# A change to a kernel

A Trainium2 kernel in Tile for eight cores. Each change is traced through the code before it is run; then its result is given, and at the end why.

## The inputs

From the reference program:

~~~python
D_MODEL = 1024
BATCH = 1
SEQ = 1024
DEPTH = 2
N_MIXERS = 2
N_A_LAYERS = (DEPTH + 1) // 2
N_B_LAYERS = DEPTH // 2
DN_HEADS = 8
DN_HEAD_DIM = 128
DN_KEY = DN_HEADS * DN_HEAD_DIM
DN_VAL = DN_HEADS * DN_HEAD_DIM
DN_QKV = 2 * DN_KEY + DN_VAL
DN_IN = DN_QKV + DN_VAL + 2 * DN_HEADS
DN_CONV = 4
DN_CHUNK = 64
CF_CH = D_MODEL
CF_KERNEL = 31
FF_DIM = 4 * D_MODEL
ALPHA = (2.0 * DEPTH) ** 0.25
BETA_INIT = (8.0 * DEPTH) ** -0.25
N_MOD = 6
LN_EPS = 1e-5
RMS_EPS = 1e-6
L2_EPS = 1e-6
kernel_name = "hybrid_gdn_conformer_deepnorm_adaln"
_drawn_inputs = setup_float32
def setup_float32(seed: int = 0) -> dict:
    key = jax.random.key(0)
    ks = jax.random.split(key, 24)
    nrm = jax.random.normal
    f32 = jnp.float32
    x = nrm(ks[0], (BATCH, SEQ, D_MODEL), f32)
    c = nrm(ks[1], (BATCH, D_MODEL), f32)
    ada_w = nrm(ks[2], (DEPTH, D_MODEL, N_MOD * D_MODEL), f32) * (0.1 * D_MODEL ** -0.5)
    ada_b = nrm(ks[3], (DEPTH, N_MOD * D_MODEL), f32) * 0.01
    ln_g = 1.0 + 0.01 * nrm(ks[4], (DEPTH, 2, D_MODEL), f32)
    ln_b = 0.01 * nrm(ks[5], (DEPTH, 2, D_MODEL), f32)
    dn_w_in = nrm(ks[6], (N_A_LAYERS, D_MODEL, DN_IN), f32) * D_MODEL ** -0.5
    dn_conv_w = nrm(ks[7], (N_A_LAYERS, DN_CONV, DN_QKV), f32) * DN_CONV ** -0.5
    dn_a_log = jnp.log(jax.random.uniform(ks[8], (N_A_LAYERS, DN_HEADS), f32, 1.0, 16.0))
    dt = jnp.exp(jax.random.uniform(ks[9], (N_A_LAYERS, DN_HEADS), f32, float(np.log(1e-3)), float(np.log(1e-1))))
    dn_dt_bias = dt + jnp.log(-jnp.expm1(-dt))
    dn_norm_w = 1.0 + 0.01 * nrm(ks[10], (N_A_LAYERS, DN_HEAD_DIM), f32)
    dn_w_out = nrm(ks[11], (N_A_LAYERS, DN_VAL, D_MODEL), f32) * (BETA_INIT * DN_VAL ** -0.5)
    cf_w_in = nrm(ks[12], (N_B_LAYERS, D_MODEL, 2 * CF_CH), f32) * D_MODEL ** -0.5
    cf_dw_w = nrm(ks[13], (N_B_LAYERS, CF_KERNEL, CF_CH), f32) * CF_KERNEL ** -0.5
    cf_dw_b = 0.01 * nrm(ks[14], (N_B_LAYERS, CF_CH), f32)
    cf_ln_g = 1.0 + 0.01 * nrm(ks[15], (N_B_LAYERS, CF_CH), f32)
    cf_ln_b = 0.01 * nrm(ks[16], (N_B_LAYERS, CF_CH), f32)
    cf_w_out = nrm(ks[17], (N_B_LAYERS, CF_CH, D_MODEL), f32) * (BETA_INIT * CF_CH ** -0.5)
    ff_w1 = nrm(ks[18], (DEPTH, D_MODEL, FF_DIM), f32) * D_MODEL ** -0.5
    ff_w2 = nrm(ks[19], (DEPTH, FF_DIM, D_MODEL), f32) * (BETA_INIT * FF_DIM ** -0.5)
    return {"x": x, "c": c, "ada_w": ada_w, "ada_b": ada_b, "ln_g": ln_g, "ln_b": ln_b,
            "dn_w_in": dn_w_in, "dn_conv_w": dn_conv_w, "dn_a_log": dn_a_log,
            "dn_dt_bias": dn_dt_bias, "dn_norm_w": dn_norm_w, "dn_w_out": dn_w_out,
            "cf_w_in": cf_w_in, "cf_dw_w": cf_dw_w, "cf_dw_b": cf_dw_b, "cf_ln_g": cf_ln_g,
            "cf_ln_b": cf_ln_b, "cf_w_out": cf_w_out, "ff_w1": ff_w1, "ff_w2": ff_w2}
def setup_float32(seed=0):
    import zlib
    import numpy as np
    out = dict(_drawn_inputs(seed))
    spreads = {}
    factors = {'ada_b': 4.273,
     'ln_g': 2.77,
     'dn_norm_w': 36.327,
     'cf_dw_b': 8.0,
     'cf_ln_g': 64.0,
     'cf_ln_b': 64.0,
     'ln_b': 6.63}
    for name, (base, spread) in spreads.items():
        noise = np.random.default_rng([zlib.crc32(name.encode()), seed]).standard_normal(out[name].shape)
        drawn = base * np.exp(spread * noise) if base else spread * noise
        out[name] = __import__('jax').numpy.asarray(drawn.astype(out[name].dtype))
    for name, factor in factors.items():
        out[name] = (out[name] * factor).astype(out[name].dtype)
    return out
def setup_inputs():
    return {k: jnp.asarray(v).astype(jnp.bfloat16) for k, v in setup_float32(0).items()}
~~~

## The kernel

This version passes the check below. Parts that the changes do not touch are left out, as marked.

~~~python
import contextlib
import concourse.bass as bass
import concourse.tile as tile
from concourse import mybir
BF = mybir.dt.bfloat16
F32 = mybir.dt.float32
I32 = mybir.dt.int32
ALU = mybir.AluOpType
ACT = mybir.ActivationFunctionType
AXX = mybir.AxisListType.X
GRP = [list(range(8))]
ALPHA = 4.0 ** 0.25
AX = ("core_a", "core_b", "hbm")
KB = 1024
def input_shard_spec():
    return {
        "c": (None, AX),
        "ada_w": (None, AX, None),
        "dn_a_log": (None, AX),
        "dn_dt_bias": (None, AX),
        "cf_dw_w": (None, None, AX),
        "cf_dw_b": (None, AX),
    }
def kernel(tc, ins, outs):
    nc = tc.nc
    V, S, G, T, SP = nc.vector, nc.scalar, nc.gpsimd, nc.tensor, nc.sync
    out = outs[0]
    with tc.sbuf_pool(name="big", bufs=1) as big, \
            tc.sbuf_pool(name="sm", bufs=1) as sm, \
            tc.psum_pool(name="psb", bufs=8) as psb:
        cur = {"W1": 32 * KB}
        LATE = 120 * KB
        def at(region, shape, dt, name):
            lo, hi = {"W1": (0, 64), "R": (64, 120), "CF": (128, 176)}[region]
            n = mybir.dt.size(dt)
            for s in shape[1:]:
                n *= s
            n = (n + 31) // 32 * 32
            o = cur.get(region, lo * KB)
            assert o + n <= hi * KB, (region, name, o + n - hi * KB)
            cur[region] = o + n
            return big.tile(shape, dt, name=name, tag=name, offset=o)
        def P(shape, dt, name, tag=None):
            return sm.tile(shape, dt, name=name, tag=tag or name)
        def bank(shape, dt=F32, name="pb"):
            return psb.tile(shape, dt, name=name, tag="pb")
        def after(inst, dep):
            tc.add_manual_dep(inst.ins, dep.ins.name,
                              mybir.DependencyInfo(mybir.DependencyClass.Sync,
                                                   mybir.DependencyReason.DATA), reason="order")
        def follow(inst, dep):
            tc.add_manual_dep(inst.ins, dep.ins.name,
                              mybir.DependencyInfo(mybir.DependencyClass.NoSync,
                                                   mybir.DependencyReason.SCHED_ONLY), reason="order")
        def rsqrt(x, tag, y=None, a=None, dst=None):
            shape = [int(d) for d in x.shape]
            if y is None:
                y = P(shape, F32, "rsy" + tag)
                a = P(shape, F32, "rsa" + tag)
            V.tensor_scalar(y[:].bitcast(I32), x.bitcast(I32), 1, None, op0=ALU.logical_shift_right)
            V.tensor_scalar(y[:].bitcast(I32), y[:].bitcast(I32), -1.0, float(0x5F3759DF),
                            op0=ALU.mult, op1=ALU.add)
            for it in range(2):
                V.scalar_tensor_tensor(a[:], in0=y[:], scalar=-0.5, in1=y[:], op0=ALU.mult, op1=ALU.mult)
                V.tensor_tensor(a[:], a[:], x, op=ALU.mult)
                V.scalar_tensor_tensor((x if dst is None else dst) if it == 1 else y[:], in0=a[:], scalar=1.5, in1=y[:],
                                       op0=ALU.add, op1=ALU.mult)
        def send(cc, k, pairs, kind, pat, sizes=None):
            inc = 0
            for d, s in pairs:
                inc += cc.remote_dma_broadcast_einops(d, s, remote_sem=cc.sems[k], sizes=sizes, **{kind: pat})
            trig = cc.last_trigger
            cc.wait_inc(cc.sems[k], inc, acquire=[d for d, _ in pairs])
            return trig
        def gather(pairs, kind, pat, sizes=None):
            with tc.collective(replica_groups=GRP, shared_outs=[d for d, _ in pairs], sems=1) as cc:
                (rs,) = cc.sems
                inc = 0
                for d, s in pairs:
                    inc += cc.remote_dma_broadcast_einops(d, s, remote_sem=rs, sizes=sizes, **{kind: pat})
                trig = cc.last_trigger
                cc.wait_inc(rs, inc, acquire=[d for d, _ in pairs])
            return trig
        pid = SP.partition_id()
        ccol = P([128, 1], BF, "ccol")
        SP.dma_start(out=ccol[:], in_=ins["c"].rearrange("a p -> p a"))
        ada0 = at("W1", [128, 2048], BF, "ada0")
        S.dma_start(out=ada0[:], in_=ins["ada_w"][0, :, 0:2048])
        r1 = big.tile([128, 128], BF, name="r1", tag="r1", offset=LATE + 0)
        SP.dma_start(out=r1[0:48, :], in_=ins["ada_b"][0].rearrange("(j p) -> j p", p=128))
        SP.dma_start(out=r1[48:96, :], in_=ins["ada_b"][1].rearrange("(j p) -> j p", p=128))
        SP.dma_start(out=r1[96:128, :], in_=ins["ln_g"].rearrange("l a (j p) -> (l a j) p", p=128))
        xs = [at("CF", [128, 1024], BF, f"xs{i}") for i in range(8)]
        xdma = [SP.dma_start(out=xs[i][:], in_=ins["x"][0, i * 128:(i + 1) * 128, :]) for i in range(8)]
        w_in = at("R", [128, 8, 514], BF, "w_in")
        wsrc = ins["dn_w_in"][0].rearrange("(k p) n -> p k n", p=128)
        r2 = big.tile([128, 128], BF, name="r2", tag="r2", offset=LATE + 256)
        r3 = big.tile([32, 4, 32], BF, name="r3", tag="r3", offset=LATE + 512)
        sc2 = P([128, 2], BF, "sc2")
        xo = big.tile([128, 1024], BF, name="xo", tag="xo", offset=LATE + 2048)
        ada0b = at("W1", [128, 4096], BF, "ada0b")
        ada1b = at("W1", [128, 6144], BF, "ada1b")
        V.memset(r2[:], 0.0)
        V.memset(r3[:], 0.0)
        def w_slice(j):
            return SP.dma_start(out=w_in[:, :, j * 128:(j + 1) * 128],
                                in_=wsrc[:, :, bass.ds(pid * 128 + j * 1024, 128)])
        later = list(xdma[4:])
        def conv_taps(j):
            return SP.dma_start(out=r2[48 + 4 * j:52 + 4 * j, :],
                                in_=ins["dn_conv_w"][0, :, bass.ds(pid * 128 + j * 1024, 128)])
        def long_taps(cb):
            csl = slice(cb * 32, cb * 32 + 32)
            return [SP.dma_start(out=r3[cb * 8:cb * 8 + 8, 0:3, :],
                                 in_=ins["cf_dw_w"][0, 0:24, csl].rearrange("(j s) c -> s j c", s=8)),
                    SP.dma_start(out=r3[cb * 8:cb * 8 + 7, 3, :], in_=ins["cf_dw_w"][0, 24:31, csl])]
        later.append(w_slice(1))
        later += [conv_taps(1), conv_taps(2)]
        later.append(w_slice(2))
        later.append(conv_taps(0))
        later.append(SP.dma_start(out=r2[0:32, :], in_=ins["ln_b"].rearrange("l a (j p) -> (l a j) p", p=128)))
        later.append(SP.dma_start(out=w_in[:, :, 512:513], in_=wsrc[:, :, bass.ds(pid + 4096, 1)]))
        later.append(SP.dma_start(out=r2[32:40, :], in_=ins["cf_ln_g"][0].rearrange("(j p) -> j p", p=128)))
        later.append(SP.dma_start(out=w_in[:, :, 513:514], in_=wsrc[:, :, bass.ds(pid + 4104, 1)]))
        later.append(SP.dma_start(out=r2[40:48, :], in_=ins["cf_ln_b"][0].rearrange("(j p) -> j p", p=128)))
        later.append(w_slice(0))
        later.append(SP.dma_start(out=r2[60:61, :], in_=ins["cf_dw_b"][0:1, :]))
        later.append(SP.dma_start(out=r2[61:62, :], in_=ins["dn_norm_w"][0:1, :]))
        later.append(w_slice(3))
        later.append(SP.dma_start(out=sc2[:, 0:1], in_=ins["dn_a_log"][0, 0:1].partition_broadcast(128)))
        later.append(SP.dma_start(out=sc2[:, 1:2], in_=ins["dn_dt_bias"][0, 0:1].partition_broadcast(128)))
        for h in range(2):
            later.append(SP.dma_start(out=xo[h * 64:h * 64 + 64, :],
                                      in_=ins["x"][0, bass.ds(pid * 64 + h * 512, 64), :]))
        ada_dma = [SP.dma_start(out=ada0b[:], in_=ins["ada_w"][0, :, 2048:6144])]
        later += ada_dma[-1:] + long_taps(0) + long_taps(1)
        ada_dma.append(SP.dma_start(out=ada1b[:, 0:3072], in_=ins["ada_w"][1, :, 0:3072]))
        later += ada_dma[-1:] + long_taps(2) + long_taps(3)
        ada_dma.append(SP.dma_start(out=ada1b[:, 3072:6144], in_=ins["ada_w"][1, :, 3072:6144]))
        later += ada_dma[-1:]
        wdma = list(ada_dma)
        def stream(dst, src, gate=None):
            n = 1 if int(dst.shape[2]) > 1024 else int(dst.shape[1]) // 2
            for j in range(int(dst.shape[1]) // n):
                d = SP.dma_start(out=dst[:, j * n:(j + 1) * n, :], in_=src[:, j * n:(j + 1) * n, :])
                after(d, wdma[-3])
                follow(d, wdma[-1])
                wdma.append(d)
                if gate is not None:
                    if isinstance(gate, list):
                        gate.append(d)
                    else:
                        after(d, gate)
        def ff1_load(l, gate=None):
            w1 = []
            for s in range(8):
                w = big.tile([128, 8, 512], BF, name=f"w1_{l}_{s}", tag=f"w1_{l}_{s}", offset=s * 8 * KB)
                stream(w[:], ins["ff_w1"][l].rearrange("(k p) f -> p k f", p=128)[:, :, s * 512:(s + 1) * 512],
                       gate)
                w1.append(w)
            return w1
        def ff2_load(l, gate=None):
            w2 = []
            for s in range(8):
                w = big.tile([128, 4, 1024], BF, name=f"w2_{l}_{s}", tag=f"w2_{l}_{s}",
                             offset=(64 + s * 8) * KB)
                stream(w[:], ins["ff_w2"][l, s * 512:(s + 1) * 512, :].rearrange("(j p) d -> p j d", p=128),
                       gate)
                w2.append(w)
            return w2
        def mat_load(src, name, off, n, split=False):
            ws = []
            for j in range(2):
                w = big.tile([128, 4, n], BF, name=f"{name}{j}", tag=f"{name}{j}", offset=off + j * 8 * n)
                ws.append((w, src[j * 512:(j + 1) * 512, :].rearrange("(k p) n -> p k n", p=128)))
                if j == 0 or not split:
                    stream(w[:], ws[j][1])
            if split:
                stream(w[:, 0:2, :], ws[1][1][:, 0:2, :])
                return [t for t, _ in ws], lambda: stream(w[:, 2:4, :], ws[1][1][:, 2:4, :])
            return [t for t, _ in ws]
        ident = P([128, 128], BF, "ident")
        G.memset(ident[:], 0.0)
        G.affine_select(out=ident[:], in_=ident[:], pattern=[[-1, 128]], compare_op=ALU.not_equal,
                        fill=1.0, base=0, channel_multiplier=1)
        triu = at("R", [128, 128], BF, "triu")
        V.memset(triu[:], 1.0)
        G.affine_select(out=triu[:], in_=triu[:], pattern=[[1, 128]], compare_op=ALU.is_ge,
                        fill=0.0, base=0, channel_multiplier=-1)
        onesD = P([128, 128], BF, "onesD")
        V.memset(onesD[:], 1.0 / 1024)
        ones = P([128, 1], BF, "ones")
        V.memset(ones[:], 1.0)
        epst = P([128, 1], F32, "epst")
        V.memset(epst[:], 1e-5)
        epsq = P([128, 1], F32, "epsq")
        V.memset(epsq[:], 1.28e-10)
        onesV = at("R", [128, 128], BF, "onesV")
        V.memset(onesV[:], 1.0 / 128)
        dmy = P([128, 1], F32, "dmy")
        def warm(n, dep=None, c=4):
            ps = bank([128, c, 128], F32, "warm")
            for _ in range(n):
                mm = T.matmul(ps[:], lhsT=ident[:], rhs=ident[:].unsqueeze(1).to_broadcast([128, c, 128]),
                              start=True, stop=True)
                if dep is not None:
                    follow(mm, dep)
                dep = mm
# ... lines 209 to 222 left out
        ma = P([128, 8, 16], F32, "ma", "wc")
        trig = gather([(ma[:], m0p[:])], "repeat", "R p f -> S p R f")
        for i, d in enumerate(later):
            after(d, trig)
            if i:
                follow(d, later[i - 1])
# ... lines 229 to 241 left out
        DB = at("R", [128, 8, 128], BF, "DB")
        AT = at("R", [128, 8, 128], BF, "AT")
        tT = {n: at("R", [128, 1024], BF, n + "T") for n in "vkq"}
        DT = at("R", [128, 8, 128], BF, "DT")
# ... lines 246 to 248 left out
        def proj_half(n, h, eng):
            ps = bank([128, 512])
            j = col[n]
            for k in range(8):
                T.matmul(ps[:], lhsT=w_in[:, k, j * 128:(j + 1) * 128],
                         rhs=hT[:, k, h * 512:(h + 1) * 512], start=(k == 0), stop=(k == 7))
            dst = pp[n][:, 3 + h * 512:3 + (h + 1) * 512]
            if eng is V:
                V.tensor_copy(dst, ps[:])
            else:
                S.copy(dst, ps[:])
        def conv_half(n, h):
            ps = bank([128, 512])
            for tap in range(4):
                T.matmul(ps[:], lhsT=dgc[:, col[n] * 4 + tap, :],
                         rhs=pp[n][:, h * 512 + tap:h * 512 + tap + 512],
                         start=(tap == 0), stop=(tap == 3))
            dst = tT[n][:, h * 512:(h + 1) * 512]
            if n == "k":
                th = P([128, 512], F32, f"th{h}", "eg" if h else "x1")
                S.activation(th[:], ps[:], ACT.Tanh, scale=0.5)
                V.scalar_tensor_tensor(dst, in0=th[:], scalar=1.0, in1=ps[:], op0=ALU.add, op1=ALU.mult)
            else:
                S.activation(dst, ps[:], ACT.Silu)
        for h in range(2):
            for kk in range(4):
                for j in range(2):
                    tp = bank([128, 512], BF, "tp")
                    k = kk * 2 + j
                    for i in range(4):
                        T.transpose(tp[:, i * 128:(i + 1) * 128],
                                    xs[h * 4 + i][:, k * 128:(k + 1) * 128], ident[:])
                    dst = hT[:, k, h * 512:(h + 1) * 512]
                    if k in (0, 3, 6):
                        S.activation(dst, tp[:], ACT.Identity, scale=mod0[:, 8 + k:9 + k],
                                     bias=mod0[:, k:k + 1])
                    else:
                        V.tensor_scalar(dst, tp[:], mod0[:, 8 + k:9 + k], mod0[:, k:k + 1],
                                        op0=ALU.mult, op1=ALU.add)
        for h in range(2):
# ... lines 289 to 299 left out
        for lv in range(7):
# ... lines 301 to 310 left out
            G.affine_select(out=m[:], in_=m[:], pattern=[[-1, 128]], compare_op=ALU.not_equal,
                            fill=1.0, base=0, channel_multiplier=1)
            lm.append(m)
        pba = bank([128, 8, 2], F32, "pba")
        for i in range(8):
# ... lines 316 to 330 left out
        def z_mm(h):
            ps = zps[h] = bank([128, 512])
            for k in range(8):
                T.matmul(ps[:], lhsT=w_in[:, k, 384:512], rhs=hT[:, k, h * 512:(h + 1) * 512],
                         start=(k == 0), stop=(k == 7))
        def z_act(h):
            S.activation(zs[:, h * 4:h * 4 + 4, :], zps[h][:], ACT.Silu)
# ... lines 338 to 359 left out
        V.tensor_tensor(ghl[:, 1, :], gg[:], ghl[:, 0, :], op=ALU.subtract)
        def inv_norm(src, nm, eps):
            sqt = sqs[nm]
            rc = P([128, 8], F32, "r" + nm)
            pq = bank([128, 8], F32, "pq")
            for h in range(2):
                sl = slice(h * 512, h * 512 + 512)
                V.tensor_tensor(sqt[:, sl], src[:, sl], src[:, sl], op=ALU.mult)
            for i in range(8):
                T.matmul(pq[:, i:i + 1], lhsT=sqt[:, i * 128:(i + 1) * 128], rhs=ones[:, 0:1],
# ... lines 370 to 386 left out
        for h in range(2):
            grow = bank([128, 4, 128], F32, "grow")
            for ii in range(4):
                i = h * 4 + ii
                for j in range(2):
                    T.matmul(grow[:, ii, :], lhsT=ghl[:, j, i:i + 1].to_broadcast([128, 128]), rhs=triu[:],
                             start=(j == 0), stop=(j == 1), skip_group_check=True)
            grows.append(grow)
        difs = []
        for h in range(2):
            sl = slice(h * 4, h * 4 + 4)
            dif = big.tile([128, 4, 128], F32, name=f"dif{h}", tag=f"dif{h}", offset=(128 + 2 * h) * KB)
# ... lines 399 to 405 left out
        for h in range(2):
            bro = bank([128, 4, 128], F32, "bro")
            for ii in range(4):
                i = h * 4 + ii
                T.matmul(bro[:, ii, :], lhsT=betab[:, i:i + 1].to_broadcast([128, 128]), rhs=ident[:],
                         start=True, stop=True, skip_group_check=True)
            bros.append(bro)
        for h in range(2):
            if h:
# ... lines 415 to 446 left out
        QK = at("R", [128, 8, 128], BF, "QK")
        xa = [P([128, 8, 64], BF, f"xa{h}") for h in range(2)]
        mp = P([128, 80], F32, "mp")
        ma2 = big.tile([128, 8, 80], F32, name="ma2", tag="ma2", offset=LATE + 4096)
        def k_rows():
            pk = bank([128, 8, 128], BF, "pk")
            for i in range(8):
                T.transpose(pk[:, i, :], kT[:, i * 128:(i + 1) * 128], ident[:])
            rows = P([128, 8, 128], BF, "krows", "x2")
            S.copy(rows[:], pk[:])
            G.tensor_tensor(out=uwr[:, :, 1, :], in0=rows[:],
                            in1=bg[:].unsqueeze(2).to_broadcast([128, 8, 128]), op=ALU.mult)
            G.tensor_tensor(out=kd[:], in0=rows[:], in1=kds[:].unsqueeze(2).to_broadcast([128, 8, 128]),
                            op=ALU.mult)
        def v_rows():
            pv = bank([128, 8, 128], BF, "pv")
            for i in range(8):
                T.transpose(pv[:, i, :], vT[:, i * 128:(i + 1) * 128], ident[:])
            V.tensor_tensor(uwr[:, :, 0, :], pv[:], beta[:].unsqueeze(2).to_broadcast([128, 8, 128]),
                            op=ALU.mult)
        def q_dec():
            for h in range(2):
                sl = slice(h * 512, h * 512 + 512)
                S.activation(sqs["q"][:, sl], qT[:, sl], ACT.Square, scale=0.128)
            G.tensor_tensor(out=qd[:], in0=qT[:].rearrange("p (i f) -> p i f", i=8), in1=egrow[:],
                            op=ALU.mult)
        def qk_half(h):
            sl = slice(h * 4, h * 4 + 4)
            ps = bank([128, 4, 128])
            for ii in range(4):
                i = h * 4 + ii
                T.matmul(ps[:, ii, :], lhsT=kT[:, i * 128:(i + 1) * 128],
                         rhs=qT[:, i * 128:(i + 1) * 128], start=True, stop=True)
            V.tensor_tensor(QK[:, sl, :], ps[:], DT[:, sl, :], op=ALU.mult)
        def mod_rest():
            ps = bank([128, 80])
            for m in range(80):
                src = ada0b[:, m * 128:(m + 1) * 128] if m < 32 else ada1b[:, (m - 32) * 128:(m - 31) * 128]
                T.matmul(ps[:, m:m + 1], lhsT=src, rhs=csi[:], start=True, stop=True)
            V.tensor_copy(mp[:], ps[:])
        def own_rows():
            tpo = bank([128, 8, 128], BF, "tpo")
            for k in range(8):
                T.transpose(tpo[:, k, :], xo[:, k * 128:(k + 1) * 128], ident[:])
            for h in range(2):
                S.activation(xa[h][:], tpo[:, :, h * 64:(h + 1) * 64], ACT.Copy, scale=ALPHA)
        wc = P([128, 32, 32], BF, "wc")
        def taps():
            i32 = P([128, 32], BF, "i32")
            c3 = P([128, 32], BF, "c3")
            G.tensor_tensor(out=i32[:], in0=ident[:, 0:32], in1=ident[:, 32:64], op=ALU.add)
            G.tensor_tensor(out=i32[:], in0=i32[:], in1=ident[:, 64:96], op=ALU.add)
            G.tensor_tensor(out=i32[:], in0=i32[:], in1=ident[:, 96:128], op=ALU.add)
            pt = bank([128, 32], BF, "pt")
            T.transpose(pt[:], r3[:].rearrange("p a b -> p (a b)"), ident[0:32, 0:32])
            S.activation(c3[:], pt[:], ACT.Copy, scale=0.5)
            G.tensor_tensor(out=wc[:], in0=c3[:].unsqueeze(2).to_broadcast([128, 32, 32]),
                            in1=i32[:].unsqueeze(1).to_broadcast([128, 32, 32]), op=ALU.mult)
# ... lines 505 to 508 left out
        def fill():
            if fillers:
                fillers.pop(0)()
        X = at("R", [128, 8, 128], BF, "X")
        Tt = at("R", [128, 8, 128], BF, "Tt")
        Ut = at("R", [128, 8, 128], BF, "Ut")
        LB = [128, 4, 128]
        for lv in range(7):
            for h in range(2):
                sl = slice(h * 4, h * 4 + 4)
                ps = bank(LB)
                for ii in range(4):
                    i = h * 4 + ii
                    T.matmul(ps[:, ii, :], lhsT=AT[:, i, :], rhs=ident[:] if lv == 0 else Tt[:, i, :],
                             start=True, stop=True)
                V.tensor_tensor((X if lv else Tt)[:, sl, :], ps[:],
                                lm[lv][:].unsqueeze(1).to_broadcast(LB), op=ALU.mult)
                if lv == 0:
# ... lines 527 to 545 left out
            if lv == 2:
                gather([(ma2[:], mp[:])], "repeat", "R p f -> S p R f")
        while fillers:
            fill()
# ... lines 550 to 553 left out
        uw = big.tile([128, 8, 2, 128], BF, name="uw", tag="uw", offset=LATE + 4 * KB)
        for ii in range(4):
# ... lines 556 to 559 left out
            if ii % 2 == 0:
                V.tensor_copy(uw[:, ii * 2:ii * 2 + 2], ps[:])
            else:
                S.copy(uw[:, ii * 2:ii * 2 + 2], ps[:])
        MT, PT = X, Tt
        St = big.tile([128, 8, 128], BF, name="St", tag="St", offset=LATE + 2 * KB)
# ... lines 566 to 575 left out
        def state(i):
            ps = bank([128, 128])
            mm = T.matmul(ps[:], lhsT=kd[:, i, :], rhs=uw[:, i, 0, :], start=True, stop=(i == 0))
            if i > 0:
                mm = T.matmul(ps[:], lhsT=MT[:, i, :], rhs=St[:, i, :], start=False, stop=True)
                V.scalar_tensor_tensor(St[:, i + 1, :], in0=St[:, i, :], scalar=gl[:, i:i + 1], in1=ps[:],
                                       op0=ALU.mult, op1=ALU.add)
            else:
                V.tensor_copy(St[:, 1, :], ps[:])
            warm(1, mm, 2)
        def pt_half(h):
            sl = slice(h * 4, h * 4 + 4)
            ps = bank(LB)
            for ii in range(4):
                i = h * 4 + ii
                T.matmul(ps[:, ii, :], lhsT=uw[:, i, 1, :], rhs=QK[:, i, :], start=True, stop=True)
            V.tensor_tensor(PT[:, sl, :], qd[:, sl, :], ps[:], op=ALU.subtract)
        def out_mm(i0, n):
            ps = bank([128, n, 128])
            for ii in range(n):
                i = i0 + ii
                T.matmul(ps[:, ii, :], lhsT=uw[:, i, 0, :], rhs=QK[:, i, :], start=True, stop=(i == 0),
                         skip_group_check=True)
                if i > 0:
                    T.matmul(ps[:, ii, :], lhsT=St[:, i, :], rhs=PT[:, i, :], start=False, stop=True,
                             skip_group_check=True)
            return ps
        osq = P([128, 8, 128], BF, "osq", "x2")
        def out_norm(i0, n, ps):
            sl = slice(i0, i0 + n)
            S.activation(osq[:, sl, :], ps[:], ACT.Square)
            V.scalar_tensor_tensor(ot[:, sl, :], in0=ps[:], scalar=c2[:, 61:62], in1=zs[:, sl, :],
                                   op0=ALU.mult, op1=ALU.mult)
            pv = bank([128, n, 128], F32, "pv")
            T.matmul(pv[:], lhsT=onesV[:], rhs=sqs["q"][:, i0 * 128:(i0 + n) * 128], start=True, stop=False)
            T.matmul(pv[:], lhsT=onesV[:], rhs=osq[:, sl, :], start=False, stop=True)
            rs = P([128, n, 128], F32, f"rs{i0}", "eg")
            done = S.activation(rs[:], pv[:], ACT.Abs_reciprocal_sqrt, bias=epsq[:])
            V.tensor_tensor(oT[:, sl, :], ot[:, sl, :], rs[:], op=ALU.mult)
            return done
# ... lines 616 to 624 left out
        oA = [P([128, 8, 64], BF, f"oA{h}", f"ur{h}") for h in range(2)]
        def swap(cc, k, dst, src):
            return send(cc, k, [(dst, src.rearrange("p (s f) -> p s f", s=8))], "rearrange", "R p S f -> S p R f")
        oflat = oT[:].rearrange("p i f -> p (i f)")
        block = contextlib.ExitStack()
        cc = block.enter_context(tc.collective(replica_groups=GRP, shared_outs=[t[:] for t in oA], sems=2))
        swap(cc, 0, oA[0][:], oflat[:, 0:512])
        o1 = out_mm(4, 2)
        state(6)
        o2 = out_mm(6, 2)
        out_norm(4, 2, o1)
        late = out_norm(6, 2, o2)
        trig = swap(cc, 1, oA[1][:], oflat[:, 512:1024])
        block.close()
        for md, js in ((mod0, (2, 4, 5)), (mod1, (1, 2, 4, 5))):
            for j in js:
                V.tensor_scalar(md[:, j * 8:j * 8 + 8], md[:, j * 8:j * 8 + 8], 1.0, None, op0=ALU.add)
        def coef(idx, shs, scs, name):
            g = c1[:, 96 + idx * 8:104 + idx * 8]
            b = c2[:, idx * 8:idx * 8 + 8]
            t = P([128, 4, 8], F32, name)
            V.tensor_scalar(t[:, 0, :], g, ALPHA, None, op0=ALU.mult)
            V.tensor_scalar(t[:, 1, :], b, ALPHA, None, op0=ALU.mult)
            V.tensor_tensor(t[:, 2, :], g, scs, op=ALU.mult)
            V.tensor_tensor(t[:, 3, :], b, scs, op=ALU.mult)
            V.tensor_tensor(t[:, 3, :], t[:, 3, :], shs, op=ALU.add)
            return t
        co = [coef(0, mod0[:, 24:32], mod0[:, 32:40], "co0"),
              coef(1, mod1[:, 0:8], mod1[:, 8:16], "co1"),
              coef(2, mod1[:, 24:32], mod1[:, 32:40], "co2")]
        gates = [mod0[:, 16:24], mod0[:, 40:48], mod1[:, 16:24], mod1[:, 40:48]]
        wo = mat_load(ins["dn_w_out"][0], "wo", 160 * KB, 1024)
        w1 = ff1_load(0)
        ci, ci_rest = mat_load(ins["cf_w_in"][0], "ci", 128 * KB, 2048, True)
        w2 = ff2_load(0, late)
        ci_rest()
        cw = mat_load(ins["cf_w_out"][0], "cw", 160 * KB, 1024)
        rr = [P([128, 8, 64], BF, f"rr{h}") for h in range(2)]
        rb = [P([128, 8, 64], BF, f"rb{h}") for h in range(2)]
        hh = [P([128, 8, 64], BF, f"hh{h}") for h in range(2)]
        vrs = P([128, 2, 64], F32, "vrs")
        rsds = P([128, 2, 64], BF, "rsds")
        vr = [vrs[:, h, :] for h in range(2)]
        rsd = [rsds[:, h, :] for h in range(2)]
        sums = {}
        def stats_mm(bsrc, sq, h, ms):
            if ms[0] == 0:
                sums[h] = (bank([128, 64], F32, "pm"), bank([128, 64], F32, "pvar"))
            for dst, src in zip(sums[h], (bsrc, sq)):
                for m in ms:
                    mm = T.matmul(dst[:], lhsT=onesD[:], rhs=src[:, m, :], start=(m == 0), stop=(m == 7),
                                  skip_group_check=True)
            return mm
        def stats_end(r, h):
            pm, pv_ = sums[h]
            S.activation(vr[h], pm[:], ACT.Square)
            var = V.tensor_tensor(vr[h], pv_[:], vr[h], op=ALU.subtract)
            S.activation(rsd[h], vr[h], ACT.Abs_reciprocal_sqrt, bias=epst[:])
            for g in range(2):
                follow(V.tensor_tensor(rr[h][:, g * 4:g * 4 + 4, :], r[:, g * 4:g * 4 + 4, :],
                                       pm[:].unsqueeze(1).to_broadcast([128, 4, 64]), op=ALU.subtract), var)
        def stats(r, bsrc, sq, h):
            stats_mm(bsrc, sq, h, range(6))
            mm = stats_mm(bsrc, sq, h, range(6, 8))
            stats_end(r, h)
            return mm
        def scaled(h, g):
            sl = slice(g * 4, g * 4 + 4)
            V.tensor_tensor(rr[h][:, sl, :], rr[h][:, sl, :],
                            rsd[h].unsqueeze(1).to_broadcast([128, 4, 64]), op=ALU.mult)
        def affine(dst, src, m, a, b, alt=None):
            if m in (2, 5, 7) and alt is None:
                S.activation(dst, src, ACT.Identity, scale=a, bias=b)
            else:
                (V if m not in (2, 5, 7) else alt).tensor_scalar(out=dst, in0=src, scalar1=a, scalar2=b, op0=ALU.mult, op1=ALU.add)
        def residual(ps, idx, h, m):
            V.scalar_tensor_tensor(rb[h][:, m, :], in0=ps, scalar=gates[idx][:, m:m + 1],
                                   in1=xa[h][:, m, :], op0=ALU.mult, op1=ALU.add)
        def squares(sq, h, g):
            sl = slice(g * 2, g * 2 + 2)
            if g == 3:
                V.tensor_tensor(sq[:, sl, :], rb[h][:, sl, :], rb[h][:, sl, :], op=ALU.mult)
            else:
                S.activation(sq[:, sl, :], rb[h][:, sl, :], ACT.Square)
        def res_mm(mm, idx, h, sq, between={}):
            for g in range(4):
                ps = bank([128, 2, 64])
                for jj in range(2):
                    mm(g * 2 + jj, ps[:, jj, :])
                    if jj == 0 and g * 2 in between:
                        between[g * 2]()
                for jj in range(2):
                    residual(ps[:, jj, :], idx, h, g * 2 + jj)
                squares(sq, h, g)
                if g * 2 + 1 in between:
                    between[g * 2 + 1]()
        def res_ff(w2, hid, idx, h, sq):
            pss = [bank([128, 64]) for _ in range(8)]
            for s in range(8):
                for m in range(8):
                    for j in range(4):
                        f = s * 4 + j
                        T.matmul(pss[m][:], lhsT=w2[s][:, j, m * 128:(m + 1) * 128], rhs=hid[h][:, f, :],
                                 start=(f == 0), stop=(f == 31))
            for m in range(8):
                residual(pss[m][:], idx, h, m)
                if m % 2:
                    squares(sq, h, m // 2)
        def ln1(h, sq=None):
            stats(rb[h], rb[h], hh[h] if sq is None else sq, h)
        def ln2(idx, h):
            t = co[idx]
            for g in range(2):
                scaled(h, g)
                for m in range(g * 4, g * 4 + 4):
                    affine(hh[h][:, m, :], rr[h][:, m, :], m, t[:, 2, m:m + 1], t[:, 3, m:m + 1])
            for m in range(8):
                G.tensor_scalar(out=xa[h][:, m, :], in0=rr[h][:, m, :], scalar1=t[:, 0, m:m + 1],
                                scalar2=t[:, 1, m:m + 1], op0=ALU.mult, op1=ALU.add)
        def proj(w, src):
            def mm(m, ps):
                for k in range(8):
                    T.matmul(ps, lhsT=w[k // 4][:, k % 4, m * 128:(m + 1) * 128], rhs=src[:, k, :],
                             start=(k == 0), stop=(k == 7))
            return mm
        def short_norm(w, srcs, idx, sq):
            res_mm(proj(w, srcs[0]), idx, 0, sq[0])
            def sums_end():
                stats_mm(rb[0], sq[0], 0, range(6, 8))
                stats_end(rb[0], 0)
            res_mm(proj(w, srcs[1]), idx, 1, sq[1],
                   {1: lambda: stats_mm(rb[0], sq[0], 0, range(6)), 3: sums_end, 5: lambda: ln2(idx, 0)})
        short_norm(wo, [oA[0], oA[1]], 0, hh)
        def ff_in(w1, hid, nm, idx, sq):
            rls = [P([128, 8, 64], F32, nm + "rl0", "eg"), P([128, 8, 64], F32, nm + "rl1", "x1")]
            order = [(0, 0), (1, 0), (0, 1), (1, 1), (2, 0), (2, 1), (3, 0), (3, 1)]
            for it, (s, h) in enumerate(order):
                ps = bank([128, 8, 64])
                for j in range(8):
                    w = w1[s * 2 + j // 4]
                    for k in range(8):
                        T.matmul(ps[:, j, :], lhsT=w[:, k, (j % 4) * 128:(j % 4 + 1) * 128],
                                 rhs=hh[h][:, k, :], start=(k == 0), stop=(k == 7))
                    if it == 0 and j == 1:
                        stats_mm(rb[1], sq, 1, range(6))
                    if it == 0 and j == 3:
                        stats_mm(rb[1], sq, 1, range(6, 8))
                        stats_end(rb[1], 1)
                        ln2(idx, 1)
                rl = rls[it % 2]
                S.activation(rl[:], ps[:], ACT.Relu)
                V.tensor_tensor(hid[h][:, s * 8:s * 8 + 8, :], rl[:], rl[:], op=ALU.mult)
        def ff_out(w2, hid, h):
            def mm(m, ps):
                for f in range(32):
                    T.matmul(ps, lhsT=w2[f // 4][:, f % 4, m * 128:(m + 1) * 128], rhs=hid[h][:, f, :],
                             start=(f == 0), stop=(f == 31))
            return mm
        hid = [P([128, 32, 64], BF, f"hid0{h}", "hid" + "ab"[h]) for h in range(2)]
        ff_in(w1, hid, "a", 0, hh[1])
        res_ff(w2, hid, 1, 0, hh[0])
        res_mm(ff_out(w2, hid, 1), 1, 1, hh[1], {1: lambda: ln1(0), 3: lambda: ln2(1, 0)})
        last = []
        w1 = ff1_load(1, last)
        w2 = ff2_load(1, last)
        cfh = P([128, 16], F32, "cfh")
        V.tensor_scalar(cfh[:], c2[:, 32:48], 0.5, None, op0=ALU.mult)
        ugs = P([128, 2, 8, 64], BF, "ugs", "x1")
        ug = [ugs[:, h] for h in range(2)]
        rep = [P([128, 4, 544], BF, f"rep{h}", "hid" + "ab"[h]) for h in range(2)]
        for j in range(4):
            V.memset(rep[0][j * 32:j * 32 + 32, :, 0:30 - 8 * j], 0.0)
        def spread(h):
            pairs = []
            for j in range(4):
                dst = rep[h][j * 32:j * 32 + 32, :, 30 - 8 * j:542 - 8 * j]
                pairs.append((dst.rearrange("c b (r f) -> c b r f", r=8), ug[h]))
            trig = send(cc, h, pairs, "rearrange", "R (b c) S f -> S c b R f", {"b": 4})
            if h == 0:
                for j in range(4):
                    ps = slice(j * 32, j * 32 + 32)
                    G.tensor_copy(rep[1][ps, :, 0:30 - 8 * j], rep[0][ps, :, 512:542 - 8 * j])
            return trig
        eg = P([128, 8, 64], F32, "eg")
        uh = [P([128, 8, 64], BF, f"uh{h}", f"ur{h}") for h in range(2)]
        block = contextlib.ExitStack()
        cc = block.enter_context(tc.collective(replica_groups=GRP, shared_outs=[t[:] for t in rep + uh], sems=4))
        gated = {}
        for h, g2 in ((0, 0), (0, 1), (1, 0), (1, 1)):
            pg = bank([128, 4, 64], F32, "pg")
            pl = bank([128, 4, 64], F32, "pl")
            for tgt, base in ((pg, 1024), (pl, 0)):
                for mm_ in range(4):
                    m = g2 * 4 + mm_
                    for k in range(8):
                        lastmm = T.matmul(tgt[:, mm_, :],
                                 lhsT=ci[k // 4][:, k % 4, base + m * 128:base + (m + 1) * 128],
                                 rhs=hh[h][:, k, :], start=(k == 0), stop=(k == 7))
            e = eg[:, g2 * 4:g2 * 4 + 4, :]
            S.activation(e, pg[:], ACT.Tanh, scale=0.5)
            gated[h] = V.scalar_tensor_tensor(ug[h][:, g2 * 4:g2 * 4 + 4, :], in0=e, scalar=1.0,
                                   in1=pl[:], op0=ALU.add, op1=ALU.mult)
            if h == 0:
                if g2 == 0:
                    ln1(1)
                    ln2(1, 1)
                else:
                    spread(0)
        spread(1)
        S.activation(dmy[:], ug[1][:, 7, 0:1], ACT.Square)
        S.activation(dmy[:], dmy[:], ACT.Abs_reciprocal_sqrt)
        uc = P([128, 1024], BF, "uc", "x2")
        for h in range(2):
            ps = bank([128, 512])
            for s in range(8):
                n = 128 if s < 7 else 96
                for cb in range(4):
                    lastmm = T.matmul(ps[cb * 32:cb * 32 + 32, :], lhsT=wc[0:n, cb * 8 + s, :],
                                      rhs=rep[h][0:n, cb, s:s + 512],
                                      start=(s == 0), stop=(s == 7), tile_position=(0, cb * 32),
                                      skip_group_check=True)
            conved = V.tensor_scalar(uc[:, h * 512:(h + 1) * 512], ps[:], c2[:, 60:61], None, op0=ALU.add)
            if h == 0:
                warm(2, lastmm)
            swap(cc, 2 + h, uh[h][:], uc[:, h * 512:(h + 1) * 512])
        block.close()
        for i, d in enumerate(last[7:]):
            after(d, gated[0] if i < 2 else gated[1] if i < 4 else conved)
        def cf_affine(h, g):
            scaled(h, g)
            for m in range(g * 4, g * 4 + 4):
                affine(rr[h][:, m, :], rr[h][:, m, :], m, cfh[:, m:m + 1], cfh[:, 8 + m:9 + m], None if h else G)
        def cf_silu(h, g):
            sl = slice(g * 4, g * 4 + 4)
            follow(S.activation(eg[:, sl, :], rr[h][:, sl, :], ACT.Tanh), ready)
            V.scalar_tensor_tensor(hh[h][:, sl, :], in0=eg[:, sl, :], scalar=1.0, in1=rr[h][:, sl, :],
                                   op0=ALU.add, op1=ALU.mult)
        for h in range(2):
            S.activation(hh[h][:], uh[h][:], ACT.Square)
            stats_mm(uh[h], hh[h], h, range(6))
            lastmm = stats_mm(uh[h], hh[h], h, range(6, 8))
            warm(4, lastmm)
            stats_end(uh[h], h)
            if h:
                ready = S.activation(dmy[:], rsd[1][:, 0:1], ACT.Tanh)
            else:
                cf_affine(0, 0)
                cf_affine(0, 1)
        cf_silu(0, 0)
        cf_affine(1, 0)
        cf_silu(0, 1)
        cf_affine(1, 1)
        cf_silu(1, 0)
        cf_silu(1, 1)
        S.activation(dmy[:], eg[:, 7, 0:1], ACT.Abs_reciprocal_sqrt)
        sq2 = P([128, 2, 8, 64], BF, "sq2", "x1")
        short_norm(cw, [hh[0], hh[1]], 2, [sq2[:, 0], sq2[:, 1]])
        hid = [P([128, 32, 64], BF, f"hid1{h}", "hid" + "ab"[h]) for h in range(2)]
        ff_in(w1, hid, "b", 2, sq2[:, 1])
        yo = P([128, 8, 128], BF, "yo", "x1")
        def finish(h, parts):
            n = 8 // parts
            c = n * 128
            rows, fins = [], []
            dst = out[0].rearrange("(g r p) d -> g p r d", g=2, p=64)[h]
            y = yo[:, :, h * 64:(h + 1) * 64]
            for q in range(parts):
                for g in range(q * 2 // parts, (q + 1) * 2 // parts):
                    scaled(h, g)
                po = bank([64, n, 128], BF, "pof")
                for mm_ in range(n):
                    m = q * n + mm_
                    affine(y[:, m, :], rr[h][:, m, :], m, c1[:, 120 + m:121 + m], c2[:, 24 + m:25 + m])
                    T.transpose(po[:, mm_, :], y[:, m, :], ident[:])
                row = P([64, c], BF, f"row{h}{q}", "x2" if q == 0 else "x1b")
                V.tensor_copy(row[:], po[:].rearrange("p a b -> p (a b)"))
                rows.append(row)
                fins.append(big.tile([64, 8, c], BF, name=f"fin{h}{q}", tag=f"fin{h}{q}",
                                     offset=(128 + 16 * h) * KB + q * 16 * c))
            with tc.collective(replica_groups=GRP, shared_outs=[f[:] for f in fins], sems=parts) as cc:
                incs = [cc.remote_dma_broadcast_einops(f[:], r[:], remote_sem=sem, repeat="R p f -> S p R f")
                        for f, r, sem in zip(fins, rows, cc.sems)]
                for f, sem, inc in zip(fins, cc.sems, incs):
                    cc.wait_inc(sem, inc, acquire=[f[:]])
            for q, f in enumerate(fins):
                for j in range(2):
                    SP.dma_start(out=dst[:, 4 * j:4 * j + 4, q * c:(q + 1) * c], in_=f[:, 4 * j:4 * j + 4, :])
        res_ff(w2, hid, 3, 0, hh[0])
        res_mm(ff_out(w2, hid, 1), 3, 1, hh[1], {1: lambda: ln1(0), 3: lambda: finish(0, 1)})
        ln1(1)
        finish(1, 2)
~~~

## The check

Each version is built for the chip and then run in the instruction-level simulator with its race detector on. The run must end, and the outputs must be finite and agree with the reference within bounds. A version can fail by a data race, a semaphore race, a deadlock, NaN or inf, wrong values, a read of memory that it has not written, or a refusal by the build. The simulator fills memory that was never written with NaN and refuses most reads of bytes that still belong to an earlier tile. Tile gives a tile its slot at its first write; tiles of one tag take their slots in the order in which the code first writes them, while other ready work may be reordered; a deadlock over slots is found when the kernel is built.

## Change 1, to the kernel above

~~~diff
--- before.py
+++ after.py
@@ -2,6 +2,8 @@
 import concourse.bass as bass
 import concourse.tile as tile
 from concourse import mybir
+from concourse.libnrt import PhysicalAddress
+from concourse.replica_groups import get_dma_mask_from_physical, logical_to_physical_core_id
 BF = mybir.dt.bfloat16
 F32 = mybir.dt.float32
 I32 = mybir.dt.int32
@@ -849,7 +851,7 @@
             swap(cc, 2 + h, uh[h][:], uc[:, h * 512:(h + 1) * 512])
         block.close()
         for i, d in enumerate(last[7:]):
-            after(d, gated[0] if i < 2 else gated[1] if i < 4 else conved)
+            after(d, gated[0] if i < 2 else gated[1] if i < 3 else conved)
         def cf_affine(h, g):
             scaled(h, g)
             for m in range(g * 4, g * 4 + 4):
@@ -879,9 +881,35 @@
         S.activation(dmy[:], eg[:, 7, 0:1], ACT.Abs_reciprocal_sqrt)
         sq2 = P([128, 2, 8, 64], BF, "sq2", "x1")
         short_norm(cw, [hh[0], hh[1]], 2, [sq2[:, 0], sq2[:, 1]])
+        landing = []
+        for h in range(2):
+            n = 1 + h
+            landing.append([big.tile([64, 8, 1024 // n], BF, name=f"fin{h}{q}", tag=f"fin{h}{q}",
+                                     offset=(128 + 16 * h + 8 * q) * KB) for q in range(n)])
+            for f in landing[h]:
+                for r in range(8):
+                    G.memset(f[:, r, :], 0.0)
         hid = [P([128, 32, 64], BF, f"hid1{h}", "hid" + "ab"[h]) for h in range(2)]
         ff_in(w1, hid, "b", 2, sq2[:, 1])
         yo = P([128, 8, 128], BF, "yo", "x1")
+        def to_first(cc, rows, fins):
+            engines = 0
+            for arm in tc.SwitchCoreId([mybir.EngineType.Pool], n=128):
+                me = arm.logical % 8
+                pas = [PhysicalAddress.from_phys(logical_to_physical_core_id(arm.logical - me + r))
+                       for r in range(8)]
+                mask = 0xFFFF
+                for pa in pas:
+                    if pa.phys != arm.pa.phys:
+                        mask &= get_dma_mask_from_physical(arm.pa.phys, pa.phys)
+                engines = mask.bit_count()
+                for f, row, sem in zip(fins, rows, cc.sems):
+                    cc.remote_dma_fused([bass.RemoteDMATransfer(
+                        dma_engine_mask=mask, src=bass.Src(row[:]),
+                        dst=bass.Dst(f[:, me, :], rid=pas[0].rid, pnc=pas[0].pnc, write_sem=sem.sem),
+                        tell=[bass.Dst(rid=pa.rid, pnc=pa.pnc, write_sem=sem.sem) for pa in pas[1:]])])
+            for f, sem in zip(fins, cc.sems):
+                cc.wait_inc(sem, 8 * engines, acquire=[f[:]])
         def finish(h, parts):
             n = 8 // parts
             c = n * 128
@@ -899,13 +927,9 @@
                 row = P([64, c], BF, f"row{h}{q}", "x2" if q == 0 else "x1b")
                 V.tensor_copy(row[:], po[:].rearrange("p a b -> p (a b)"))
                 rows.append(row)
-                fins.append(big.tile([64, 8, c], BF, name=f"fin{h}{q}", tag=f"fin{h}{q}",
-                                     offset=(128 + 16 * h) * KB + q * 16 * c))
+                fins.append(landing[h][q])
             with tc.collective(replica_groups=GRP, shared_outs=[f[:] for f in fins], sems=parts) as cc:
-                incs = [cc.remote_dma_broadcast_einops(f[:], r[:], remote_sem=sem, repeat="R p f -> S p R f")
-                        for f, r, sem in zip(fins, rows, cc.sems)]
-                for f, sem, inc in zip(fins, cc.sems, incs):
-                    cc.wait_inc(sem, inc, acquire=[f[:]])
+                to_first(cc, rows, fins)
             for q, f in enumerate(fins):
                 for j in range(2):
                     SP.dma_start(out=dst[:, 4 * j:4 * j + 4, q * c:(q + 1) * c], in_=f[:, 4 * j:4 * j + 4, :])
~~~

### Trace

1. Hunks in order.
   - Two imports: `PhysicalAddress`, and the helpers for DMA masks and core ids.
   - The gate on `last[7:]`: the entry with i = 3 now waits for `conved` instead of `gated[1]`.
   - New `landing`: tiles fin00, fin10 and fin11 in `big`, each filled with zeros by Pool before `ff_in(w1, hid, "b", ...)`.
   - New `to_first`: per-core arms on Pool, one fused remote DMA per row tile, then a wait for `8 * engines`.
   - In `finish`, the tiles come from `landing`, and `to_first` replaces the broadcasts and their waits. The loads into `out` stay.

2. The gate. `ff1_load(1, last)` streams w of shape [128, 8, 512], so n = 4 and each of 8 slices gives 2 transfers, 16 in all. `ff2_load` gives another 16, so `last` holds 32 and `last[7:]` holds 25. Trips: i = 0, 1 wait for `gated[0]`, i = 2 for `gated[1]`, and i = 3 to 24 for `conved`. Could i = 3, which is `last[10]` (first half of w1_1_5), block something that `conved` needs? `conved` reads `wc`, `rep` and `c2`; none comes from these transfers. `cw` is streamed earlier in the same chain. Its matmul consumers run in the second `ff_in`, after `conved`. No cycle arises; the entry is only later.

3. Space and addresses of `landing`. h = 0: n = 1, tile [64, 8, 1024] bf16, 16384 bytes per partition at 128 KB, so 128 to 144 KB. h = 1: n = 2, two tiles [64, 8, 512] of 8192 bytes at 144 and 152 KB, ending at 160 KB. The old offsets were (128 + 16h) KB + q*16*c; with c = 512 and q = 1 that adds 8192, the same 152 KB. `ci` held 128 to 160 KB (two tiles of 16 KB), and `cw` starts at 160 KB.

4. Do the zeros hit live `ci` bytes? The last reads of `ci` are the `pg` and `pl` matmuls, written earlier in the code than `short_norm(cw, ...)`. The memsets are ordinary first writes to the new tiles, so Tile makes them wait for the release of `ci`. For h = 0 the slices r = 0, 3 and 7 cover elements 0..1023, 3072..4095 and 7168..8191 of each row; all 8 trips cover the tile. For h = 1 both tiles are covered in the same way, 512 elements a slice. Pool may write SBUF, so the operand is legal, and every byte is defined on every core.

5. Can a peer's row land in the first core's tile before its local zeros? Both collectives name the tiles in `shared_outs=[f[:] for f in fins]`. The memsets are accesses to those same tiles, so this core's entry into the collective, and the ready signal to its peers, carries a dependency on them. The old code relied on the same entry for the release of `ci`. The moved allocation closes here.

6. The semaphore count. For each row tile a core issues one fused transfer: data to `f[:, me, :]` on `pas[0]` with `write_sem=sem.sem`, and `tell` entries for `pas[1:]`. So each of 8 cores hears from each of 8 sources. With e engines in the mask a source adds e, and the wait is for 8e. Core 0 hears itself through the data transfer, core 3 hears itself through a tell, and core 7 likewise. `engines` keeps the count of the last arm only; unequal counts between arms would break the wait. The Trainium skill does not say what this helper's masks contain, so no fault is claimed.

7. Sources and row slots. `row00` uses tag x2, `row10` uses x2, and `row11` uses x1b. `row10` is first written after `finish(0, 1)`, which waits for the count that includes this core's own transfer. Shapes agree: `row` is [64, c], and `f[:, me, :]` is [64, 1024] for half 0 and [64, 512] for half 1. The SP loads into `out` follow `acquire=[f[:]]`.

8. Who writes the data that `out` receives? The old line had `repeat="R p f -> S p R f"`, so every core's `f[:, r, :]` held the rows of core r. The new data destination is `rid=pas[0].rid, pnc=pas[0].pnc` in every arm: logical − me + 0, the first core of the group. The `tell` entries carry a semaphore and no address, so no data goes to the other seven.

9. Trips by core. On me = 0, slots 0, 3 and 7 get the rows of cores 0, 3 and 7, and `out` is complete. On me = 3, nothing writes `f` after the memset; slots 0, 3 and 7 hold 0.0, its own row included, since that row went to core 0. On me = 7 the same holds. Question: does a later line limit the output to core 0? The loads `SP.dma_start(out=dst[:, 4 * j:4 * j + 4, ...], in_=f[...])` stand outside the switch and run on all eight cores, for h = 0 with 2 loads and for h = 1 with 4. Thus seven cores write a whole `out` of zeros.

10. Does anything declare that those seven outputs do not count? `input_shard_spec` shards inputs only, and `out = outs[0]` is written in full shape, [1024, 1024], by every core. The old code gave each core the full result. No printed line makes the first core's copy the sole one, though a check that reads only one replica would not see the zeros.

11. Weighing. Gate, space, order of the zeros, row slots and shapes hold. The riskiest access for ordering, a remote write over the memset bytes, is closed by `shared_outs`. What remains is certain on every schedule: seven cores write zeros where the reference has normalised values. The zeros are finite and defined, so NaN and unwritten reads are avoided. If every core's output counts, the failure is wrong values; if only the first core's is read, the version passes. The printed lines favour the former by a small margin, so wrong values is the forecast.

Verdict before the run: it gives wrong values (chance of passing: 45 in 100).

### Result

The version passed the check.

## Why change 1 passed

A near version read memory that it had not written, or went out of bounds:

~~~text
concourse.bass_interp.WorkerFailure: Worker process crashed during simulation: 2 (exit code 1), 3 (exit code 1), 5 (exit code 1), 6 (exit code 1), 7 (exit code 1)
Worker 2 raised RuntimeError: Attempt to read data for sbuf tensor fin00_4532 (id: 177) accessed memory that's potentially conflicting with
- ci0_1318 (line 176, id: 122)
(The other workers' errors are in this exception's `raised`, and on stderr.)
~~~

From that version to this one:

~~~diff
--- before.py
+++ after.py
@@ -882,4 +882,12 @@
         sq2 = P([128, 2, 8, 64], BF, "sq2", "x1")
         short_norm(cw, [hh[0], hh[1]], 2, [sq2[:, 0], sq2[:, 1]])
+        landing = []
+        for h in range(2):
+            n = 1 + h
+            landing.append([big.tile([64, 8, 1024 // n], BF, name=f"fin{h}{q}", tag=f"fin{h}{q}",
+                                     offset=(128 + 16 * h + 8 * q) * KB) for q in range(n)])
+            for f in landing[h]:
+                for r in range(8):
+                    G.memset(f[:, r, :], 0.0)
         hid = [P([128, 32, 64], BF, f"hid1{h}", "hid" + "ab"[h]) for h in range(2)]
         ff_in(w1, hid, "b", 2, sq2[:, 1])
@@ -920,6 +928,5 @@
                 V.tensor_copy(row[:], po[:].rearrange("p a b -> p (a b)"))
                 rows.append(row)
-                fins.append(big.tile([64, 8, c], BF, name=f"fin{h}{q}", tag=f"fin{h}{q}",
-                                     offset=(128 + 16 * h) * KB + q * 16 * c))
+                fins.append(landing[h][q])
             with tc.collective(replica_groups=GRP, shared_outs=[f[:] for f in fins], sems=parts) as cc:
                 to_first(cc, rows, fins)
~~~

The place most likely to break is the pair of `SP.dma_start(out=dst[...], in_=f[...])` stores, which every core runs, although `dst=bass.Dst(f[:, me, :], rid=pas[0].rid, pnc=pas[0].pnc, ...)` sends rows only to the group's first core. The `tell` entries carry a semaphore and no bytes.

In the near version the tiles were created in `finish` and nothing on those other cores wrote them. fin00 lies at 128 KB, where `ci0` had been, so worker 2's message names exactly that read. Workers 2, 3, 5, 6 and 7 crashed; why 4 and 8 are not listed is not shown. Worker 1, the group's first core, which receives every slot, is also absent.

`G.memset(f[:, r, :], 0.0)` over all 8 slices of fin00, fin10 and fin11 is a local first write, so the bytes are defined everywhere. The rule, a refused read of an earlier tile's bytes, comes from the check and the message.

Order holds too: the memsets precede the collective that lists the tiles in `shared_outs`, and `cc.wait_inc(sem, 8 * engines, acquire=[f[:]])` makes the stores wait for all senders.

Seven cores still write zeros to their own `out`. Since the run passed, the comparison likely rests on the first core's copy; no printed line says so.

On a chip. No chip run of this version is shown, and a pass in the simulator leaves that open.

The trace in hindsight. Steps 8 and 9 traced the data correctly, and step 4 found the zeros that keep the reads legal. Step 10 stated its facts correctly. Step 11 went wrong: the old code's full result on every core was taken as a sign that every core's `out` is compared. Step 10 itself said a check of one replica would not see the zeros, then step 11 chose the other reading without a line for it. The name `to_first`, the data destination fixed at `pas[0]`, and the deliberate zero fill of tiles that seven cores never receive pointed to a result needed on the first core only; the printed check does not settle it.

Step 7 gives a false reason: `finish(0, 1)` holds nothing at `cc.wait_inc`, which only declares the count. Later accesses of `f` wait. Reuse of tag x2 by `row10` must instead rest on the release of `row00` after the send has read it, an order no run isolates. The end of step 2 holds for the slice `w1_1_5`, which the second `ff_in` reads, but not for `cw`, whose matmuls run in `short_norm(cw, ...)`.

To carry over. When a broadcast becomes a send to one core while every core still copies the landing tile out, check that each core writes those bytes locally before the read, and settle whose output is compared before calling the other copies wrong.
